# A change to a kernel

A Trainium2 kernel in raw Bass. Each change is traced through the code before it is run; then its result is given, and at the end why.

## The inputs

From the reference program:

~~~python
D_MODEL = 2048
BATCH = 1
SEQ = 256
DEPTH = 1
CONV_WIDTH = D_MODEL // 2
CONV_K = 3
HEAD_DIM = 128
ATTN_WIDTH = D_MODEL // 2
N_HEADS = ATTN_WIDTH // HEAD_DIM
D_FF = 4 * D_MODEL
BLOCK_Q = 128
EPS = 1e-6
SPLIT_SIZES = (CONV_WIDTH, CONV_WIDTH, CONV_WIDTH,
               ATTN_WIDTH, ATTN_WIDTH, ATTN_WIDTH,
               N_HEADS, D_MODEL, D_MODEL)
IN_COLS = sum(SPLIT_SIZES)
SPLIT_POINTS = tuple(int(v) for v in np.cumsum(SPLIT_SIZES)[:-1])
ATTN_WIDTH_2 = D_MODEL // 2
ATTN_HEAD_DIM = 128
N_ATTN_HEADS = ATTN_WIDTH_2 // ATTN_HEAD_DIM
SSM_WIDTH = D_MODEL - ATTN_WIDTH_2
SSM_HEAD_DIM = 64
N_SSM_HEADS = SSM_WIDTH // SSM_HEAD_DIM
N_SSM_GROUPS = 2
SSM_HEADS_PER_GROUP = N_SSM_HEADS // N_SSM_GROUPS
D_STATE = 128
SSM_CONV = 4
SSM_CHUNK = 256
SSM_CONV_CH = SSM_WIDTH + 2 * N_SSM_GROUPS * D_STATE
MOBA_BLOCK = 256
MOBA_TOPK = 3
MOBA_Q_CHUNK = 32
REL_BUCKETS = 32
REL_MAX_DIST = 128
FFN_DIM = 5632
FFN_CONV = 3
_drawn_inputs = setup_inputs
def setup_inputs(seed=0):
    out = dict(first_inputs(seed))
    for name, value in second_inputs(seed + 1).items():
        if name != "x":
            out[name + "_2"] = value
    return out
def setup_inputs(seed=0):
    import zlib
    import numpy as np
    out = dict(_drawn_inputs(seed))
    spreads = {}
    factors = {'g_mix': 2.786,
     'b_gate': 8.0,
     'g_mlp': 3.231,
     'g_final': 2.797,
     'b_ada_2': 3.964,
     'norm_mix_g_2': 3.108,
     'rel_bias_2': 3.818,
     'attn_norm_g_2': 5.19,
     'conv_ssm_b_2': 32.357,
     'd_skip_2': 196.433,
     'ssm_norm_g_2': 5.956,
     'norm_ffn_g_2': 3.938,
     'conv_ffn_b_2': 21.662}
    for name, (base, spread) in spreads.items():
        noise = np.random.default_rng([zlib.crc32(name.encode()), seed]).standard_normal(out[name].shape)
        drawn = base * np.exp(spread * noise) if base else spread * noise
        out[name] = __import__('jax').numpy.asarray(drawn.astype(out[name].dtype))
    for name, factor in factors.items():
        out[name] = (out[name] * factor).astype(out[name].dtype)
    return out
~~~

## The kernel

This version passes the check below. Parts that the changes do not touch are left out, as marked.

~~~python
from collections import namedtuple
from contextlib import ExitStack
import numpy as np
import concourse.bass as bass
from concourse import mybir
from concourse.alu_op_type import AluOpType as ALU
F32 = mybir.dt.float32
F32R = mybir.dt.float32r
ACT = mybir.ActivationFunctionType
AX_X = mybir.AxisListType.X
P = 128
T = 256
D = 2048
NC = D // P
EPS = 1e-6
FAR = -1e30
N_HEADS = 8
# ... lines 18 to 32 left out
REL_W = 384
VEC_SIZES = [("g_mix", 16), ("g_mlp", 16), ("b_gate", 32), ("conv_w", 24), ("b_f", 8), ("g_final", 16),
             ("b_ada", 96), ("g_mix2", 16), ("g_attn", 8), ("ssm_w", 48), ("ssm_b", 12),
             ("dt_bias", 16), ("a_log", 16), ("d_skip", 8), ("g_ssm", 8), ("g_ffn", 16),
             ("ffn_w", 264), ("ffn_b", 88), ("g_out", 16)]
VEC_AT, _n = {}, 0
for _name, _size in VEC_SIZES:
    VEC_AT[_name] = _n
    _n += _size
VEC_N = _n
IDENT_AT, LEOL_AT, ONEGT_AT, MASK_AT, FLIP_AT, CONST_N = 0, 128, 512, 768, 1152, 1280
GROUP1 = 2 * FF_BLOCKS
GROUP2 = 2 * FFN_BLOCKS + NC
STREAM = [("gate", 16), ("conv_in", 16), ("conv_mul", 8), ("v", 8), ("qk", 16), ("gate2", 16), ("branch", 16), ("mix", 16),
          ("ff", FF_GROUPS * GROUP1), ("in2", 24), ("in2_conv", CONV_CH), ("in2_z", 8), ("out2", 16),
          ("ffn", FFN_GROUPS * GROUP2)]
PAIR0, _n = {}, 0
for _name, _size in STREAM:
    PAIR0[_name] = _n
    _n += _size // 2
ADA0 = {"gate": 0, "conv_in": 10, "v": 26, "qk": 32, "mix": 48, "ff": 64}
# ... lines 54 to 57 left out
OUT_PARTS = [(0, 4), (4, 4), (8, 4), (12, 2), (14, 2)]
Z_BLOCKS = 44
CREDIT = 4
Tiles = namedtuple("Tiles", "qs vtok prob probT dec0 dec1")
def build(nc, t):
# ... lines 63 to 70 stand in the diff
                sems[name] = ctx.enter_context(nc.semaphore(name.replace(".", "_")))
            return sems[name]
        U = nc.alloc_sbuf_tensor_at("U", [P, NC, 2 * T], F32R, offset=base)
        G = nc.alloc_sbuf_tensor_at("G", [P, NC, 2, T], F32, offset=base)
        Z = nc.alloc_sbuf_tensor_at("Z", [P, Z_BLOCKS, T], F32, offset=base + NC * 2 * T * 4)
        B = nc.alloc_sbuf_tensor_at("B", [P, NC, 2 * T], F32R, offset=base + NC * 2 * T * 4)
        X = sb("X", [P, NC, T])
        H = sb("H", [P, NC, 2 * T], F32R)
# ... lines 79 to 84 left out
        con = sb("con", [P, CONST_N])
# ... lines 86 to 89 left out
        scratch = sb("scratch", [P, 3072])
        small = sb("small", [P, 496])
# ... lines 92 to 99 left out
        wf_raw = scratch[:, 2816:2944].rearrange("p (k n) -> p k n", k=NC)
        wdt_raw = scratch[:, 2560:2816].rearrange("p (k n) -> p k n", k=NC)
        rel = sb("rel", [REL_BUCKETS + 1, 8])
        relhot = Z[0:REL_BUCKETS + 1, 36:38, :].rearrange("p a t -> p (a t)")[:, 0:REL_W]
        relrow = Z[0:8, 38:40, :].rearrange("p a t -> p (a t)")[:, 0:REL_W]
        bank = [ctx.enter_context(nc.psum_tensor(f"bank{i}", [P, 512], F32)) for i in range(8)]
        std = bank[4][:, T:2 * T]
        ident = con[:, IDENT_AT:IDENT_AT + P]
        LEOL = con[:, LEOL_AT:LEOL_AT + 384]
        LEO, LE = LEOL[:, 0:256], LEOL[:, 0:128]
# ... lines 110 to 115 stand in the diff
        def work(i):
            return scratch[:, i * T:(i + 1) * T]
        half = [work(0), work(1)]
        total = [work(2), work(3)]
        gate_total = [work(2), work(6)]
        wide = [work(4), work(5)]
        narrow_rows = scratch[0:32, 1024:1536]
        conv = [work(6), work(7)]
        half2 = [work(8), work(9)]
        sig = [work(10), work(11)]
        c_sigs = [scratch[:, 1024:2048], scratch[:, 2048:3072]]
# ... lines 127 to 134 stand in the diff
        relb = pair_at(idle, 3328, T)
        ssm_w = pair_at(idle, 3840, 384)
        cbm = pair_at(idle, 4608, 384)
        xd = idle[:, 5376:7424]
# ... lines 139 to 150 left out
        def piece(sp, pair, s, tiles, tile_pair, first=False):
            if not first:
                sp.wait_ge(sem("w_split"), 4 * pair + s + 1)
            cols = tiles.shape[2]
# ... lines 155 to 164 left out
        def cast_high0(act, A, slot):
            act.wait_ge(sem("w_landed%d" % slot), 16)
            A(w_hi[:, slot, :], w_raw[:, slot, :], ACT.Copy).then_inc(sem("w_high"), 1)
# ... lines 168 to 175 left out
        def _(sp):
# ... lines 177 to 186 left out
            sp.dma_start(con[:, :], t["consts"]).then_inc(sem("con_landed"), 16)
            sp.dma_start(wdt_raw[:, :, :], t["w_dt"]).then_inc(sem("wdt_landed"), 16)
            sp.dma_start(rel[0:REL_BUCKETS, :], t["rel_bias"]).then_inc(sem("con_landed"), 16)
            stream(sp, PAIR0["gate"] + 1, 7, t["w_gate"], 1)
            stream(sp, PAIR0["conv_in"], PAIR0["gate2"] - PAIR0["conv_in"], t["w_z"], 0)
            stream(sp, PAIR0["gate2"], 8, t["w_gate"], 8)
            stream(sp, PAIR0["branch"], 8, t["w_branch"], 0)
            stream(sp, PAIR0["mix"], 8, t["w_mix"], 0)
            sp.wait_ge(sem("branch.operand"), 8 + N_HEADS)
# ... lines 196 to 209 left out
        def _(pe):
            def mm(out, lhsT, rhs, start, stop):
                return nc.tensor.matmul(out, lhsT, rhs, start=start, stop=stop, skip_group_check=True)
            def unit(pair, par, buf, chunks, operand=None, operand_base=0, two_banks=False, between=None):
                cut = FIRST_CHUNKS if chunks == NC else (chunks + 1) // 2
                pe.wait_ge(sem("bank_read"), 2 * pair + par + 1)
                for h, (k0, n) in enumerate(((0, cut), (cut, chunks - cut))):
                    if h and between:
                        between()
                    pe.wait_ge(sem("w_split"), CREDIT + 4 * pair + 2 * par + h + 1)
                    dst = bank[2 * h + par] if two_banks else bank[par]
                    def high(c):
                        start = c == 0 and (h == 0 or two_banks)
                        return mm(dst[:, :], w_hi[:, 2 * par + h, c * P:(c + 1) * P], buf[:, k0 + c, :], start, False)
                    def low(c):
                        stop = c == n - 1 and (h == 1 or two_banks)
                        return mm(dst[:, T:2 * T], w_lo[:, 2 * par + h, c * P:(c + 1) * P], buf[:, k0 + c, 0:T], False, stop)
                    for c in range(n):
                        if par == 0 and operand and c % 2 == 0:
                            pe.wait_ge(sem(operand), operand_base + k0 + min(c + 2, n))
                        if c % 2 == 0:
                            high(c)
                            end = low(c)
                        else:
                            low(c)
                            end = high(c)
                    end.then_inc(sem("piece_used"), 1)
            def pair_of_units(pair, *args, **kwargs):
                for par in range(2):
                    unit(pair, par, *args, **kwargs)
            def pair_high_first(pair, operand_base):
                for par in range(2):
                    pe.wait_ge(sem("bank_read"), 2 * pair + par + 1)
                for k in range(NC):
# ... lines 244 to 247 left out
                    for par in range(2):
                        mm(bank[par][:, 0:T], w_hi[:, 2 * par + h, lhs], H[:, k, 0:T], k == 0, False)
                        mm(bank[par][:, T:2 * T], w_lo[:, 2 * par + h, lhs], H[:, k, 0:T], False, False)
                for k in range(NC):
                    h, lhs = k // FIRST_CHUNKS, slice(k % FIRST_CHUNKS * P, (k % FIRST_CHUNKS + 1) * P)
                    pe.wait_ge(sem("h_ready"), operand_base + k + 1)
                    for par in range(2):
                        end = mm(bank[par][:, T:2 * T], w_hi[:, 2 * par + h, lhs], H[:, k, T:2 * T], False, k == NC - 1)
# ... lines 256 to 259 left out
            def sum_squares(name, source=None):
# ... lines 261 to 267 left out
                mm(out[:, 0:T], ones[:, :], squares, True, True).then_inc(sem("norm.summed"), 1)
            pair_of_units(PAIR0["gate"], H, NC, "h_ready", CHUNKS["h1"])
            pair_of_units(PAIR0["gate"] + 1, H, NC)
            pe.wait_ge(sem("ones_ready"), 1)
            sum_squares("n1")
            for b in range(2):
                last = mm(bank[6][:, b:b + 1], ss[:, b * P:(b + 1) * P], ones[:, 0:1], b == 0, True)
            last.then_inc(sem("n1.tok"), 1)
            with pe.Fori(2, 8) as i:
                pair_of_units(PAIR0["gate"] + i, H, NC)
            def narrow(w, rows, nth):
                pe.wait_ge(sem("wn_split"), nth)
                for k in range(NC):
                    last = mm(bank[5][0:rows, :], w[:, k, :], H[:, k, :], k == 0, k == NC - 1)
                last.then_inc(sem("soft.rows"), 1)
            def turn_narrow(heads, nth):
                pe.wait_ge(sem("soft.copied"), nth)
                pe.wait_ge(sem("sel_ready"), 2)
                sel = small[0:2 * heads, SEL_AT[heads]:SEL_AT[heads] + heads]
                for b in range(2):
                    out = bank[4][:, b * heads:(b + 1) * heads]
                    mm(out, narrow_rows[0:2 * heads, b * P:(b + 1) * P], sel, b == 0, False)
                    last = mm(out, narrow_rows[0:heads, T + b * P:T + (b + 1) * P], sel[0:heads, :], False, True)
                last.then_inc(sem("soft.logits"), 1)
            narrow(wf, 16, 1)
            pair_of_units(PAIR0["conv_in"], H, NC)
# ... lines 294 to 304 stand in the diff
                    if h >= 2:
                        pe.wait_ge(sem(name + ".exps"), 2 * h - 2)
                    q, k = tl.qs[h % 2], zb(k0 + k_step * h)
# ... lines 308 to 318 stand in the diff
                        last = mm(s[:, 128:384], flip, relb[h % 2], False, True)
                    last.then_inc(sem(name + ".scores"), 1)
                    v = zb(v0 + h)
                    if h >= 2:
                        pe.wait_ge(sem(name + ".v_copied"), h - 1)
                    for b in range(2):
                        last = nc.tensor.transpose(bank[4 + h % 2][:, b * P:(b + 1) * P], v[:, b * P:(b + 1) * P], ident)
                    last.then_inc(sem(name + ".v_turned"), 1)
                def turn_probs(h):
# ... lines 328 to 330 left out
                    for b in range(3):
                        last = nc.tensor.transpose(bank[6][:, b * P:(b + 1) * P], tl.prob[h % 2][:, b * P:(b + 1) * P], ident)
                    last.then_inc(sem(name + ".p_turned"), 1)
                def mix(h):
                    pe.wait_ge(sem(name + ".v_copied"), h + 1)
                    pe.wait_ge(sem(name + ".p_copied"), h + 1)
                    if h:
                        pe.wait_ge(sem(out_sem), out0 + h)
                    mm(bank[7][:, 0:256], tl.vtok[h % 2][:, 0:128], tl.probT[h % 2][:, 0:256], True, False)
# ... lines 340 to 345 stand in the diff
                        scores(h + 1)
                    turn_probs(h)
# ... lines 348 to 354 stand in the diff
            with pe.Fori(0, 8) as i:
                pair_of_units(PAIR0["mix"] + i, U, NC, "merged")
            unit(PAIR0["ff"], 0, H, NC, "h_ready", CHUNKS["h2"])
            sum_squares("n2")
            unit(PAIR0["ff"], 1, H, NC)
            def ff1(g, first=0):
                with pe.Fori(first, 8) as i:
                    pair_of_units(PAIR0["ff"] + 16 * g + i, H, NC)
            def ff2(g):
                with pe.Fori(0, 8) as i:
                    pair_of_units(PAIR0["ff"] + 16 * g + 8 + i, U, NC, "ff.u_ready", 16 * g)
# ... lines 366 to 371 left out
            pe.wait_ge(sem("con_landed"), 32)
            pe.wait_ge(sem("rel_ones"), 1)
            mm(bank[6][0:8, 0:REL_W], rel[:, :], relhot, True, True).then_inc(sem("rel_made"), 1)
# ... lines 375 to 377 left out
            with pe.Fori(1, 6) as i:
                pair_of_units(PAIR0["in2"] + i, H, NC)
            narrow(wdt, 32, 2)
            pair_of_units(PAIR0["in2"] + 6, H, NC)
            turn_narrow(16, 2)
            with pe.Fori(7, 12) as i:
                pair_of_units(PAIR0["in2"] + i, H, NC)
            attention("at2", at2, 1, 8, 16, False, lambda h, par: unit(PAIR0["in2_conv"] + h, par, H, NC), "at2.out", 0)
            def z_unit(u):
                unit(PAIR0["in2_z"] + u // 2, u % 2, H, NC)
            pe.wait_ge(sem("in2_conv.out"), CONV_CH)
            for grp in range(2):
                b_, c_ = zb(40 + grp), zb(42 + grp)
                mm(bank[2 + grp][:, 0:256], b_[:, 0:128], c_, True, False)
                mm(bank[2 + grp][:, 256:384], b_[:, 128:256], c_[:, 128:256], False, True).then_inc(sem("cb_ready"), 1)
            for n in range(4):
# ... lines 394 to 398 left out
                for j in range(4):
                    last = nc.tensor.transpose(bank[4 + n % 2][:, j * P:(j + 1) * P],
                                               zb(32 + 4 * q + j)[:, b * P:(b + 1) * P], ident)
                last.then_inc(sem("xs_turned"), 1)
            def decays(h):
                pe.wait_ge(sem("ssm.decay_ready"), 2 * h + 2)
# ... lines 405 to 409 left out
                mm(s[:, 0:256], GT, at2.dec0[h % 2], True, False)
                mm(s[:, 128:256], ones[:, :], at2.dec1[h % 2], False, False)
                mm(s[:, 256:384], GT, at2.dec1[h % 2], False, True).then_inc(sem("ssm.decays"), 1)
            def outputs(h):
                j, rows = h // 2, 64 * (h % 2)
# ... lines 415 to 417 left out
                o = bank[6 + j % 2][rows:rows + 64, 0:256]
                o2 = bank[6 + j % 2][rows:rows + 64, 128:256]
                w = ssm_w[h % 2]
                mm(o, xd[:, h * 64:(h + 1) * 64], w[:, 0:256], True, False)
                mm(o2, xd[:, 1024 + h * 64:1024 + (h + 1) * 64], w[:, 256:384], False, True).then_inc(sem("ssm.out"), 1)
# ... lines 423 to 450 left out
        def _(act):
            A = nc.scalar.activation
            def cast_high(pair, par, h):
# ... lines 454 to 456 left out
                A(w_hi[:, slot, :], w_raw[:, slot, :], ACT.Copy).then_inc(sem("w_high"), 1)
            def load_sqrt():
                A(small[:, 16:17], epsb[:, 0:1], ACT.Sqrt)
            def load_sigmoid():
                A(small[:, 16:17], V("g_mix"), ACT.Sigmoid)
            def load_ada(chunk, slot):
                act.wait_ge(sem("ada_acc"), chunk)
                act.dma_start(ada_w[:, slot, :], t["w_ada"][bass.ds(chunk, 1)].rearrange("a p c -> (a p) c"))\
                    .then_inc(sem("ada_landed%d" % slot), 16)
            def take_half(pair, par, scale=1.0):
                act.wait_ge(sem("piece_used"), CREDIT + 4 * pair + 2 * par + 2)
                A(half[par], bank[par][:, T:2 * T], ACT.Copy, scale=scale).then_inc(sem("halves"), 1)
            def root(name, count=D, src=bank[4], eps=0):
                act.wait_ge(sem("norm.summed"), NTH[name])
# ... lines 471 to 477 left out
            def first_chunks(i):
                act.wait_ge(sem("x_landed%d" % i), 16)
                for k in range(4 * i, 4 * i + 4):
                    A(H[:, k, 0:T], X[:, k, :], ACT.Copy, scale=V("g_mix", k)).then_inc(sem("h_high"), 1)
# ... lines 482 to 492 left out
            def plain(pair, par, chunk=None, ahead=True):
                take_half(pair, par)
                cast_high(pair + 1, par, 0)
                cast_high(pair + 1, par, 1)
                if chunk is not None and ahead:
                    load_ada(chunk + 2, par)
            for par in range(2):
                plain(PAIR0["gate"], par)
                square(2 * par)
                square(2 * par + 1)
            for par in range(2):
                plain(PAIR0["gate"] + 1, par)
            root("n1")
            act.wait_ge(sem("n1.tok"), 1)
            A(small[:, 0:2], bank[6][:, 0:2], ACT.Sqrt, bias=epsb[:, 0:1], scale=1.0 / D).then_inc(sem("n1.stdtok"), 1)
            act.wait_ge(sem("vec_landed"), 16)
            act.wait_ge(sem("ada_credit"), 1)
            load_ada(ADA0["gate"], 0)
            load_ada(ADA0["gate"] + 1, 1)
            c_sigmoid(0)
            act.wait_ge(sem("wf_landed"), 16)
            A(wf[:, :, 0:8], wf_raw, ACT.Copy).then_inc(sem("wn_high"), 1)
            for par in range(2):
                plain(PAIR0["gate"] + 2, par)
            with act.Fori(0, 5) as i:
                for par in range(2):
                    plain(PAIR0["gate"] + 3 + i, par, ADA0["gate"] + 2 * i + par)
            def copy_narrow(rows, nth):
                act.wait_ge(sem("soft.rows"), nth)
                A(narrow_rows[0:rows, :], bank[5][0:rows, :], ACT.Copy).then_inc(sem("soft.copied"), 1)
            copy_narrow(16, 1)
            act.wait_ge(sem("wdt_landed"), 16)
            A(wdt[:, :, 0:16], wdt_raw, ACT.Copy).then_inc(sem("wn_high"), 1)
            for i in range(2):
                for par in range(2):
                    plain(PAIR0["conv_in"] + i, par, ADA0["conv_in"] + 2 * i + par)
                    if 2 * i + par == 2:
                        act.wait_ge(sem("soft.nabs"), 1)
# ... lines 531 to 539 stand in the diff
                    act.wait_ge(sem("conv_mul.y"), 2 * i + par + 1)
                    act.sem_inc(sem("wait_over"), 1)
                    A(ob(B, 2 * i + par, 0), wide[par], ACT.Copy).then_inc(sem("conv_mul.high"), 1)
            with act.Fori(0, 3) as i:
                for par in range(2):
                    plain(PAIR0["v"] + i, par, ADA0["v"] + 2 * i + par)
            for par in range(2):
                plain(PAIR0["v"] + 3, par)
# ... lines 548 to 556 stand in the diff
                    A(tl.qs[h % 2], zb(q0 + q_step * h), ACT.Copy, scale=HEAD_SCALE).then_inc(sem(name + ".q_scaled"), 1)
                def copy_values(h):
                    act.wait_ge(sem(name + ".v_turned"), h + 1)
                    if h >= 2:
                        act.wait_ge(sem(name + ".mixed"), h - 1)
                    A(tl.vtok[h % 2], bank[4 + h % 2][:, 0:256], ACT.Copy).then_inc(sem(name + ".v_copied"), 1)
                def exps(h):
                    act.wait_ge(sem(name + ".maxes"), 2 * h + 2)
                    if h >= 2:
                        act.wait_ge(sem(name + ".p_turned"), h - 1)
                    for b, (lo, up) in enumerate(((0, 128), (128, 384))):
                        c = 128 + 2 * h + b
                        A(tl.prob[h % 2][:, lo:up], bank[2 + h % 2][:, lo:up], ACT.Exp, bias=small[:, c:c + 1],
                          accum_out=small[:, c + 16:c + 17]).then_inc(sem(name + ".exps"), 1)
                def copy_probs(h):
                    act.wait_ge(sem(name + ".p_turned"), h + 1)
                    if h >= 2:
                        act.wait_ge(sem(name + ".mixed"), h - 1)
                    A(tl.probT[h % 2], bank[6][:, 0:384], ACT.Copy).then_inc(sem(name + ".p_copied"), 1)
                def high(h):
                    act.wait_ge(sem(name + ".mixed"), h + 1)
                    if out_high:
                        A(ob(B, 8 + h, 0), bank[7][:, 0:256], ACT.Copy).then_inc(sem(name + ".high"), 1)
# ... lines 580 to 585 stand in the diff
                    if h + 1 < N_HEADS:
                        scale_q(h + 1)
                    if h:
                        high(h - 1)
                    fill(h, 0)
                    if h + 1 < N_HEADS:
                        copy_values(h + 1)
                    copy_probs(h)
                    if h + 1 < N_HEADS:
# ... lines 595 to 603 stand in the diff
            load_sigmoid()
            with act.Fori(0, 8) as i:
                for par in range(2):
                    pair, m = PAIR0["branch"] + i, 2 * i + par
                    act.wait_ge(sem("branch.gated"), 2 * m + 2)
# ... lines 609 to 611 left out
                    A(half[par], bank[par][:, T:2 * T], ACT.Copy).then_inc(sem("halves_b"), 1)
                    A(half2[par], bank[2 + par][:, T:2 * T], ACT.Copy).then_inc(sem("halves_b"), 1)
# ... lines 614 to 617 left out
                    A(ob(U, m, 0), conv[par], ACT.Copy).then_inc(sem("merged_high"), 1)
            c_sigmoid(1)
            with act.Fori(0, 8) as i:
                for par in range(2):
# ... lines 622 to 626 left out
                    A(ob(H, m, 0), xb(m), ACT.Copy, scale=V("g_mlp", m)).then_inc(sem("h_high"), 1)
                    A(wide[par], xb(m), ACT.Square).then_inc(sem("mix.squared"), 1)
                    load_ada(ADA0["mix"] + m + 2, par)
# ... lines 630 to 638 left out
            def ff2_unit(pair, par, m, block, chunk, squares=False, last=False):
                if last:
                    cast_high(pair + 1, par, 0)
                take_half(pair, par)
                if not last:
# ... lines 644 to 649 left out
                if last:
# ... lines 651 to 653 left out
            def ff_group(g, final):
                pair = PAIR0["ff"] + 16 * g
                with act.Fori(0, 8) as i:
                    for par in range(2):
                        ff1_unit(pair + i, par, 16 * g + 2 * i + par, 2 * i + par, ADA0["ff"] + 32 * g + 2 * i + par)
                with act.Fori(0, 7 if final else 8) as i:
                    for par in range(2):
                        ff2_unit(pair + 8 + i, par, 16 * g + 2 * i + par, 2 * i + par, ADA0["ff"] + 32 * g + 16 + 2 * i + par, final)
# ... lines 662 to 667 left out
            for k in range(NC):
                act.wait_ge(sem("normed"), k + 1)
                A(H[:, k, 0:T], zb(16 + k), ACT.Identity, bias=mod[:, k:k + 1]).then_inc(sem("h_high"), 1)
# ... lines 671 to 675 left out
            for i in range(6, 8):
                for par in range(2):
                    plain(PAIR0["in2"] + i, par)
                    if i == 7 and par == 0:
                        A(small[:, 480:496], V("a_log", 0, 16), ACT.Exp).then_inc(sem("a_exp"), 1)
                        act.wait_ge(sem("soft.nabs"), 2)
                        A(small[:, 224:256], small[:, 256:288], ACT.Exp).then_inc(sem("soft.exp"), 1)
                        act.wait_ge(sem("soft.exp"), 2)
                        A(small[:, 288:320], small[:, 224:256], ACT.Ln, bias=1.0).then_inc(sem("soft.ln"), 1)
# ... lines 685 to 693 left out
            def z_sigmoid(grp):
                act.wait_ge(sem("bank_read"), 2 + 2 * PAIR0["in2_z"] + 4 * grp + 4)
                A(adaf[:, 1024 * grp:1024 * grp + 1024], zb(24 + 4 * grp, 4), ACT.Sigmoid).then_inc(sem("z_sig"), 1)
            def norm_high(k):
                act.wait_ge(sem("normed"), NC + k + 1)
                A(H[:, k, 0:T], work(4 + k % 4), ACT.Copy).then_inc(sem("h_high"), 1)
# ... lines 700 to 707 left out
            for h in range(SSM_HEADS):
# ... lines 709 to 711 left out
                A(at2.prob[h % 2], bank[2 + h % 2][:, 0:384], ACT.Exp).then_inc(sem("ssm.exp"), 1)
# ... lines 713 to 729 left out
            def gated_unit(name, pair, par, m, block, gate, squares, ahead=True, last=False):
# ... lines 731 to 736 left out
                if squares:
                    act.wait_ge(sem(name + ".x"), m + 1)
                    A(wide[par], xb(block), ACT.Square).then_inc(sem(name + ".squared"), 1)
                    if name == "down":
                        A(zb(block), xb(block), ACT.Copy, scale=V("g_out", block)).then_inc(sem("down.gained"), 1)
# ... lines 742 to 749 left out
            for k in range(NC):
                act.wait_ge(sem("normed"), 2 * NC + k + 1)
                A(H[:, k, 0:T], zb(16 + k), ACT.Identity, bias=mod[:, 48 + k:49 + k]).then_inc(sem("h_high"), 1)
            def ffn_group(g, final):
                pair = PAIR0["ffn"] + 19 * g
                load_sigmoid()
                with act.Fori(0, FFN_BLOCKS) as i:
# ... lines 757 to 764 left out
                    A(ob(U, i, 0), wide[0], ACT.Copy).then_inc(sem("u_high"), 1)
# ... lines 766 to 780 left out
        def _(dve):
            v = nc.vector
            TT, STT, TS = v.tensor_tensor, v.scalar_tensor_tensor, v.tensor_scalar
            links = [0]
            def link(ins):
                links[0] += 1
                ins.then_inc(sem("dve_link"), 1)
                dve.wait_ge(sem("dve_link"), links[0])
# ... lines 789 to 801 left out
            def add_ada(chunk, row, par):
                dve.wait_ge(sem("ada_landed%d" % par), turn_value(chunk, par))
                STT(ada_w[:, par, :], ada_w[:, par, :], 1.0, c_rows[row], ALU.mult, ALU.mult,
                    accum_out=ada_sum[:, bass.ds(chunk, 1)]).then_inc(sem("ada_acc"), 1)
# ... lines 806 to 821 left out
            dve.sem_inc(sem("ada_acc"), 1)
            dve.sem_inc(sem("ada_credit"), 1)
            dve.wait_ge(sem("gain_landed"), 16)
            def first_low(i):
                dve.wait_ge(sem("w_high"), i + 1)
                TT(w_lo[:, i, :], w_raw[:, i, :], w_hi[:, i, :].bitcast(F32), ALU.subtract).then_inc(sem("w_split"), 1)
            for i in range(4):
                for k in range(4 * i, 4 * i + 4):
                    dve.wait_ge(sem("h_high"), k + 1)
                    STT(H[:, k, T:2 * T], X[:, k, :], V("g_mix", k), H[:, k, 0:T].bitcast(F32), ALU.mult, ALU.subtract)\
# ... lines 832 to 848 left out
            def add_squares(n, size, other):
                dve.wait_ge(sem("x_squares"), n)
                link(TT(zb(0, size), zb(0, size), zb(other, size), ALU.add))
# ... lines 852 to 865 left out
            TT(first_gates, first_gates, R[:, :].unsqueeze(1).to_broadcast([P, 4, T]), ALU.mult)\
                .then_inc(sem("gate.out"), 4)
            link(TT(R_squared, R[:, :], R[:, :], ALU.mult))
# ... lines 869 to 871 left out
            link(v.reciprocal(small[:, 2:4], small[:, 0:2]))
            dve.wait_ge(sem("wn_high"), 1)
            TT(wf[:, :, 8:16], wf_raw, wf[:, :, 0:8].bitcast(F32), ALU.subtract).then_inc(sem("wn_split"), 1)
            silu_row(0)
            with dve.Fori(0, 5) as i:
                for par in range(2):
                    plain_normed("gate", PAIR0["gate"] + 3 + i, par, flat(G[:, bass.ds(i + 3, 1), par, :]),
                                 ADA0["gate"] + 2 * i + par)
            y, nabs, l = small[:, 48:64], small[:, 80:96], small[:, 96:112]
            logf = small[:, 112:128]
            def conv_in_unit(i, par):
                m = 2 * i + par
                plain_normed("conv_in", PAIR0["conv_in"] + i, par, zb(m), ADA0["conv_in"] + m,
                             scale=R_squared if par else R[:, :])
            dve.wait_ge(sem("con_landed"), 32)
            for heads in (8, 16):
# ... lines 888 to 893 stand in the diff
                conv_in_unit(0, par)
            dve.wait_ge(sem("soft.logits"), 1)
            for b in range(2):
                s = slice(8 * b, 8 * b + 8)
                link(STT(y[:, s], bank[4][:, s], small[:, 2 + b:3 + b], V("b_f", 0, 8), ALU.mult, ALU.add))
            STT(nabs, y, -1.0, y, ALU.mult, ALU.min).then_inc(sem("soft.nabs"), 1)
            for par in range(2):
# ... lines 901 to 909 stand in the diff
                    n = add_halves(pair, par, total[par])
                    split_low(pair + 1, par, 0)
                    dve.wait_ge(sem("bank_read"), n)
                    TT(total[par], total[par], zb(2 * m + 1), ALU.mult).then_inc(sem("conv_mul.u"), 1)
                    dve.wait_ge(sem("conv_mul.u"), m + 1)
                    u = total[par]
                    TS(conv[par], u, V("conv_w", 16 + m), None, ALU.mult).then_inc(sem("tap"), 1)
# ... lines 917 to 926 left out
                    TT(ob(B, m, 1), wide[par], ob(B, m, 0).bitcast(F32), ALU.subtract).then_inc(sem("branch.operand"), 1)
            with dve.Fori(0, 3) as i:
                for par in range(2):
                    m = 2 * i + par
                    plain_normed("v", PAIR0["v"] + i, par, zb(32 + m), ADA0["v"] + m)
            for par in range(2):
                plain_normed("v", PAIR0["v"] + 3, par, zb(38 + par))
            with dve.Fori(0, 8) as i:
                for par in range(2):
                    m = 2 * i + par
                    plain_normed("qk", PAIR0["qk"] + i, par, zb(16 + m), ADA0["qk"] + m)
            def decay_operands(name, tl, h, a0, a1):
                TS(tl.dec0[h % 2], LEO, a0, None, ALU.mult).then_inc(sem(name + ".decay_ready"), 1)
                TS(tl.dec1[h % 2], LE, a1, None, ALU.mult).then_inc(sem(name + ".decay_ready"), 1)
            def attention(name, tl, decay, fill, out_sem):
                def maxes(h):
                    dve.wait_ge(sem(name + ".scores"), h + 1)
                    for b, (lo, up) in enumerate(((0, 128), (128, 384))):
# ... lines 945 to 952 stand in the diff
                    link(v.reciprocal(small[:, c + 16:c + 18], small[:, c:c + 2]))
                    for b, (lo, up) in enumerate(((0, 128), (128, 384))):
                        TS(tl.prob[h % 2][:, lo:up], tl.prob[h % 2][:, lo:up], small[:, c + 16 + b:c + 17 + b], None, ALU.mult)\
                            .then_inc(sem(name + ".probs"), 1)
                def finish(h):
                    if decay:
                        dve.wait_ge(sem(name + ".high"), h + 1)
                        TT(ob(B, 8 + h, 1), bank[7][:, 0:256], ob(B, 8 + h, 0).bitcast(F32), ALU.subtract)\
                            .then_inc(sem(out_sem), 1)
                    else:
                        dve.wait_ge(sem(name + ".squared"), h + 1)
                        v.tensor_copy(zb(h), bank[7][:, 0:256]).then_inc(sem(out_sem), 1)
                        if h:
                            dve.wait_ge(sem("na.ss"), h)
# ... lines 967 to 975 stand in the diff
                    if h:
                        finish(h - 1)
                    fill(h, 0)
                    if h + 1 < N_HEADS:
                        maxes(h + 1)
                        normalise(h + 1)
                    fill(h, 1)
                finish(N_HEADS - 1)
            dve.wait_ge(sem("con_landed"), 32)
            attention("at1", at1, True, lambda h, par: plain_normed(
                "gate", PAIR0["gate2"] + h, par, flat(G[:, 8 + h:9 + h, par, :]), total=gate_total), "branch.operand")
            dve.sem_inc(sem("branch.gated"), 4)
            with dve.Fori(0, 8) as i:
                for par in range(2):
                    pair, m = PAIR0["branch"] + i, 2 * i + par
                    dve.wait_ge(sem("halves_b"), 2 * m + 2)
                    TT(total[par], bank[par][:, 0:T], half[par], ALU.add).then_inc(sem("branch.sum"), 1)
# ... lines 993 to 995 left out
                    dve.wait_ge(sem("branch.sum"), m + 1)
                    dve.wait_ge(sem("bank_read"), 2 + 2 * pair + par + 1)
                    TT(total[par], total[par], sig[par], ALU.mult).then_inc(sem("branch.gated"), 1)
                    TT(conv[par], conv[par], wide[par], ALU.mult).then_inc(sem("branch.gated"), 1)
                    dve.wait_ge(sem("branch.gated"), 4 + 2 * m + 2)
# ... lines 1001 to 1003 left out
                    TT(ob(U, m, 1), conv[par], ob(U, m, 0).bitcast(F32), ALU.subtract).then_inc(sem("merged"), 1)
# ... lines 1005 to 1018 left out
            with dve.Fori(0, 8) as i:
                for par in range(2):
                    pair, m = PAIR0["mix"] + i, 2 * i + par
                    add_ada(ADA0["mix"] + m, 0, par)
# ... lines 1023 to 1029 left out
                    STT(ob(H, m, 1), xb(m), V("g_mlp", m), ob(H, m, 0).bitcast(F32), ALU.mult, ALU.subtract)\
# ... lines 1031 to 1034 left out
            def ff_group(g, final):
                pair = PAIR0["ff"] + 16 * g
                with dve.Fori(0, 8) as i:
                    for par in range(2):
                        u = 2 * i + par
                        m = 16 * g + u
                        add_ada(ADA0["ff"] + 32 * g + u, int(g > 0), par)
# ... lines 1042 to 1046 left out
                        TT(ob(U, u, 1), conv[par], ob(U, u, 0).bitcast(F32), ALU.subtract).then_inc(sem("ff.u_ready"), 1)
# ... lines 1048 to 1081 left out
            dve.wait_ge(sem("ada_acc"), 1 + 2 * ADA_BLOCKS)
# ... lines 1083 to 1089 left out
            def modulated(gain, shift, chunks, normed):
                for k in range(NC):
                    STT(zb(16 + k), xb(k), gain[:, k:k + 1], R[:, :], ALU.mult, ALU.mult).then_inc(sem("normed"), 1)
                for k in range(NC):
                    dve.wait_ge(sem("h_high"), chunks + k + 1)
                    dve.wait_ge(sem("normed"), normed + k + 1)
                    STT(H[:, k, T:2 * T], zb(16 + k), mod[:, shift + k:shift + k + 1], H[:, k, 0:T].bitcast(F32),
                        ALU.add, ALU.subtract).then_inc(sem("h_ready"), 1)
# ... lines 1098 to 1137 left out
            def conv_unit(pair, par, m):
# ... lines 1139 to 1142 left out
                TS(conv[par], u, V("ssm_w", 36 + m), V("ssm_b", m), ALU.mult, ALU.add).then_inc(sem("tap"), 1)
# ... lines 1144 to 1159 left out
            dve.wait_ge(sem("na.ss"), N_HEADS)
# ... lines 1161 to 1181 left out
            def low_chunk(k):
                dve.wait_ge(sem("h_high"), CHUNKS["h4"] + k + 1)
                dve.wait_ge(sem("normed"), NC + k + 1)
                TT(H[:, k, T:2 * T], work(4 + k % 4), H[:, k, 0:T].bitcast(F32), ALU.subtract).then_inc(sem("h_ready"), 1)
# ... lines 1186 to 1188 left out
            for n in range(4):
# ... lines 1190 to 1199 left out
                TT(out, src, d_.unsqueeze(2).to_broadcast([P, 8, 64]), ALU.mult).then_inc(sem("xdt_ready"), 1)
            dve.wait_ge(sem("cb_masked"), 2)
            for h in range(SSM_HEADS):
# ... lines 1203 to 1205 left out
                TT(ssm_w[h % 2], at2.prob[h % 2], cbm[h // 8], ALU.mult).then_inc(sem("ssm.weights"), 1)
# ... lines 1207 to 1268 left out
            def ffn_conv(pair, par, m, n):
                dve.wait_ge(sem("bank_read"), n)
                u = total[par]
                TS(conv[par], u, V("ffn_w", 176 + m), V("ffn_b", m), ALU.mult, ALU.add).then_inc(sem("tap"), 1)
# ... lines 1273 to 1278 left out
            def ffn_group(g, final):
                pair = PAIR0["ffn"] + 19 * g
                with dve.Fori(0, FFN_BLOCKS) as i:
# ... lines 1282 to 1296 left out
                    TT(ob(U, i, 1), wide[0], ob(U, i, 0).bitcast(F32), ALU.subtract).then_inc(sem("ffn.u_ready"), 1)
# ... lines 1298 to 1317 left out
        def _(pool):
# ... lines 1319 to 1321 left out
            for h in range(N_HEADS):
                if h >= 2:
                    pool.wait_ge(sem("at2.scores"), h - 1)
                rows = bass.AP(t["rel_rows"].tensor, h * REL_W, [[1, P], [1, 256]])
                pool.dma_start(relb[h % 2], rows).then_inc(sem("relb_landed%d" % (h % 2)), 16)
def make_constants():
    t_ = np.arange(P)
    ident = np.eye(P)
# ... lines 1330 to 1333 left out
    con = np.concatenate([ident, le, one, le, one, gt, causal, 0 * one, causal, ident[:, ::-1]], 1)
# ... lines 1335 to 1402 left out
def kernel(**a):
# ... lines 1404 to 1412 left out
    t["rel_rows"] = nc.dram_tensor("rel_rows", (N_HEADS, REL_W), F32, kind="Internal").ap()
# ... lines 1414 to 1417 left out
~~~

## The check

Each version is built for the chip and then run in the instruction-level simulator with its race detector on. The run must end, and the outputs must be finite and agree with the reference within bounds. A version can fail by a data race, a semaphore race, a deadlock, NaN or inf, wrong values, a read of memory that it has not written, or a refusal by the build. The simulator fills memory that was never written with NaN and refuses most reads of bytes that still belong to an earlier tile.

## Change 1, to the kernel above

~~~diff
--- before.py
+++ after.py
@@ -63,8 +63,12 @@
     with ExitStack() as ctx:
         base = (nc.sbuf_base + 31) // 32 * 32
         ctx.enter_context(nc.sbuf_tensor("arena", [P, NC * 2 * T + Z_BLOCKS * T + 8], F32))
+        placed = {}
         def sb(name, shape, dt=F32):
+            placed[name] = (nc.sbuf_base + 31) // 32 * 32
             return ctx.enter_context(nc.sbuf_tensor(name, shape, dt))
+        def rounded(name, shape, over, at):
+            return nc.alloc_sbuf_tensor_at(name, shape, F32R, offset=placed[over] + 4 * at)
         sems = {}
         def sem(name):
             if name not in sems:
@@ -110,6 +114,7 @@
         ONEGT = con[:, ONEGT_AT:ONEGT_AT + 256]
         GT = ONEGT[:, 128:256]
         MASK = con[:, MASK_AT:MASK_AT + 384]
+        ident_r, MASK_r = rounded("ident_r", [P, P], "con", IDENT_AT), rounded("mask_r", [P, 384], "con", MASK_AT)
         flip = con[:, FLIP_AT:FLIP_AT + P]
         def V(name, i=0, n=1):
             return vec[:, bass.ds(VEC_AT[name] + i, n)]
@@ -127,8 +132,11 @@
         adaf = ada_w[:, :, :].rearrange("p a b -> p (a b)")
         def pair_at(area, col, size):
             return [area[:, col:col + size], area[:, col + size:col + 2 * size]]
-        at1 = Tiles(qs=pair_at(adaf, 768, T), vtok=pair_at(adaf, 1280, T), prob=pair_at(scratch, 2048, 384),
-                    probT=pair_at(scratch, 768, 384), dec0=pair_at(adaf, 0, 256), dec1=pair_at(adaf, 512, 128))
+        at1 = Tiles(qs=pair_at(scratch, 1792, T), vtok=pair_at(adaf, 1280, T), prob=pair_at(adaf, 0, 384),
+                    probT=pair_at(scratch, 768, 384), dec0=None, dec1=None)
+        log_cols = scratch[:, 2944:3024].rearrange("p (b n) -> p b n", b=2)
+        decay_rows = rounded("decay_rows", [40, 384], "scratch", 2560)
+        decay_pick = rounded("decay_pick", [40, 8], "small", 440)
         idle = G[:, :, :, :].rearrange("p a b t -> p (a b t)")
         at2 = Tiles(qs=pair_at(idle, 0, T), vtok=pair_at(idle, 512, T), prob=pair_at(idle, 1024, 384),
                     probT=pair_at(idle, 1792, 384), dec0=pair_at(idle, 2560, 256), dec1=pair_at(idle, 3072, 128))
@@ -294,11 +302,15 @@
             turn_narrow(8, 1)
             with pe.Fori(1, 8) as i:
                 pair_of_units(PAIR0["conv_in"] + i, H, NC)
+            pe.wait_ge(sem("f.log_cols"), 2)
+            mm(bank[5][0:40, 0:128], log_cols[:, 0, :], LE, True, False)
+            mm(bank[5][0:40, 128:384], log_cols[:, 0, :], LEO, False, False)
+            mm(bank[5][0:40, 256:384], log_cols[:, 1, :], LE, False, True).then_inc(sem("f.summed"), 1)
             with pe.Fori(0, 8) as i:
                 pair_of_units(PAIR0["conv_mul"] + i, H, NC)
-            with pe.Fori(0, 8) as i:
+            with pe.Fori(0, 7) as i:
                 pair_of_units(PAIR0["qk"] + i, H, NC)
-            def attention(name, tl, k_step, k0, v0, decay, fill, out_sem, out0):
+            def attention(name, tl, k_step, k0, v0, decay, fill, out_sem, out0, ahead=None):
                 def scores(h):
                     s = bank[2 + h % 2]
                     pe.wait_ge(sem(name + ".q_scaled"), h + 1)
@@ -308,11 +320,10 @@
                     mm(s[:, 0:128], q[:, 0:128], k[:, 0:128], True, False)
                     mm(s[:, 128:384], q[:, 128:256], k, False, False)
                     if decay:
-                        pe.wait_ge(sem(name + ".decay_ready"), 2 * h + 2)
-                        mm(s[:, 0:128], tl.dec0[h % 2][:, 0:128], GT, False, False)
-                        mm(s[:, 128:256], tl.dec0[h % 2][:, 128:256], GT, False, False)
-                        mm(s[:, 128:384], tl.dec1[h % 2], ONEGT, False, False)
-                        last = mm(s[:, 0:384], ident, MASK, False, True)
+                        pe.wait_ge(sem("con_rounded"), 2)
+                        pe.wait_ge(sem("f.rows"), 1)
+                        mm(s[:, 0:384], decay_pick[:, h:h + 1].to_broadcast([40, P]), decay_rows[:, :], False, False)
+                        last = mm(s[:, 0:384], ident_r[:, :], MASK_r[:, :], False, True)
                     else:
                         pe.wait_ge(sem("relb_landed%d" % (h % 2)), 16 * (h // 2 + 1))
                         mm(s[:, 0:128], flip, relb[h % 2][:, 128:256], False, False)
@@ -340,6 +351,8 @@
                     mm(bank[7][:, 128:256], tl.vtok[h % 2][:, 128:256], tl.probT[h % 2][:, 256:384], False, True)\
                         .then_inc(sem(name + ".mixed"), 1)
                 scores(0)
+                if ahead:
+                    ahead()
                 for h in range(N_HEADS):
                     fill(h, 0)
                     if h + 1 < N_HEADS:
@@ -348,7 +361,8 @@
                     fill(h, 1)
                     mix(h)
             pe.wait_ge(sem("con_landed"), 32)
-            attention("at1", at1, 2, 17, 32, True, lambda h, par: unit(PAIR0["gate2"] + h, par, H, NC), "branch.operand", 8)
+            attention("at1", at1, 2, 17, 32, True, lambda h, par: unit(PAIR0["gate2"] + h, par, H, NC), "branch.operand", 8,
+                      ahead=lambda: pair_of_units(PAIR0["qk"] + 7, H, NC))
             pair_of_units(PAIR0["branch"], B, NC, "branch.operand", two_banks=True)
             with pe.Fori(1, 8) as i:
                 pair_of_units(PAIR0["branch"] + i, B, NC, two_banks=True)
@@ -531,9 +545,15 @@
                         A(small[:, 64:80], small[:, 80:96], ACT.Exp).then_inc(sem("soft.exp"), 1)
                         act.wait_ge(sem("soft.exp"), 1)
                         A(small[:, 96:112], small[:, 64:80], ACT.Ln, bias=1.0).then_inc(sem("soft.ln"), 1)
+            act.wait_ge(sem("con_landed"), 32)
+            act.wait_ge(sem("sel_ready"), 4)
+            A(ident_r[:, :], ident, ACT.Copy).then_inc(sem("con_rounded"), 1)
+            A(MASK_r[:, :], MASK, ACT.Copy).then_inc(sem("con_rounded"), 1)
             with act.Fori(2, 8) as i:
                 for par in range(2):
                     plain(PAIR0["conv_in"] + i, par, ADA0["conv_in"] + 2 * i + par)
+            act.wait_ge(sem("f.summed"), 1)
+            A(decay_rows[:, :], bank[5][0:40, 0:384], ACT.Copy).then_inc(sem("f.rows_high"), 1)
             with act.Fori(0, 4) as i:
                 for par in range(2):
                     plain(PAIR0["conv_mul"] + i, par)
@@ -548,9 +568,7 @@
             with act.Fori(0, 7) as i:
                 for par in range(2):
                     plain(PAIR0["qk"] + i, par, ADA0["qk"] + 2 * i + par)
-            for par in range(2):
-                plain(PAIR0["qk"] + 7, par, ADA0["qk"] + 14 + par, ahead=False)
-            def attention(name, tl, q0, q_step, out_high, fill):
+            def attention(name, tl, q0, q_step, out_high, fill, ahead=None):
                 def scale_q(h):
                     if h >= 2:
                         act.wait_ge(sem(name + ".scores"), h - 1)
@@ -580,6 +598,8 @@
                     else:
                         A(zb(8 + h), bank[7][:, 0:256], ACT.Square).then_inc(sem(name + ".squared"), 1)
                 scale_q(0)
+                if ahead:
+                    ahead()
                 copy_values(0)
                 exps(0)
                 for h in range(N_HEADS):
@@ -595,9 +615,14 @@
                         exps(h + 1)
                     fill(h, 1)
                 high(N_HEADS - 1)
-            act.wait_ge(sem("qk.out"), 16)
+            def last_keys():
+                for par in range(2):
+                    plain(PAIR0["qk"] + 7, par, ADA0["qk"] + 14 + par, ahead=False)
+                act.wait_ge(sem("ada_acc"), 1 + ADA0["qk"] + 16)
+                act.wait_ge(sem("qk.out"), 16)
+            act.wait_ge(sem("qk.out"), 2)
             act.wait_ge(sem("v.out"), 8)
-            attention("at1", at1, 16, 2, True, lambda h, par: plain(PAIR0["gate2"] + h, par))
+            attention("at1", at1, 16, 2, True, lambda h, par: plain(PAIR0["gate2"] + h, par), ahead=last_keys)
             load_c_row(act, 1)
             load_ada(ADA0["mix"], 0)
             load_ada(ADA0["mix"] + 1, 1)
@@ -888,6 +913,8 @@
                 at = SEL_AT[heads]
                 TT(small[0:2 * heads, at:at + heads], ident[0:2 * heads, 0:heads], ident[0:2 * heads, heads:2 * heads], ALU.add)\
                     .then_inc(sem("sel_ready"), 1)
+            TS(decay_pick[0:32, :], ident[0:32, 0:8], -1.0, None, ALU.mult).then_inc(sem("sel_ready"), 1)
+            TS(decay_pick[32:40, :], ident[32:40, 32:40], -1.0, None, ALU.mult).then_inc(sem("sel_ready"), 1)
             dve.wait_ge(sem("wn_high"), 2)
             TT(wdt[:, :, 16:32], wdt_raw, wdt[:, :, 0:16].bitcast(F32), ALU.subtract).then_inc(sem("wn_split"), 1)
             for par in range(2):
@@ -901,9 +928,15 @@
                 conv_in_unit(1, par)
             dve.wait_ge(sem("soft.ln"), 1)
             link(STT(logf, y, 0.0, l, ALU.min, ALU.subtract))
+            link(v.memset(log_cols, 0.0))
+            for at in (0, 32):
+                v.tensor_copy(log_cols[:, :, at:at + 8], logf.rearrange("p (b h) -> p b h", b=2)).then_inc(sem("f.log_cols"), 1)
             with dve.Fori(2, 8) as i:
                 for par in range(2):
                     conv_in_unit(i, par)
+            dve.wait_ge(sem("f.rows_high"), 1)
+            TT(decay_rows[32:40, :], bank[5][32:40, 0:384], decay_rows[32:40, :].bitcast(F32), ALU.subtract)\
+                .then_inc(sem("f.rows"), 1)
             with dve.Fori(0, 4) as i:
                 for par in range(2):
                     pair, m = PAIR0["conv_mul"] + i, 2 * i + par
@@ -945,8 +978,6 @@
                         c = 128 + 2 * h + b
                         v.tensor_reduce(small[:, c:c + 1], bank[2 + h % 2][:, lo:up], AX_X, ALU.max, negate=True)\
                             .then_inc(sem(name + ".maxes"), 1)
-                    if decay and h + 2 < N_HEADS:
-                        decay_operands(name, tl, h + 2, logf[:, h + 2:h + 3], logf[:, 8 + h + 2:9 + h + 2])
                 def normalise(h):
                     dve.wait_ge(sem(name + ".exps"), 2 * h + 2)
                     c = 144 + 2 * h
@@ -967,9 +998,6 @@
                             TT(ss[:, :], ss[:, :], zb(8 + h), ALU.add).then_inc(sem("na.ss"), 1)
                         else:
                             v.tensor_copy(ss[:, :], zb(8)).then_inc(sem("na.ss"), 1)
-                if decay:
-                    for h in range(2):
-                        decay_operands(name, tl, h, logf[:, h:h + 1], logf[:, 8 + h:9 + h])
                 maxes(0)
                 normalise(0)
                 for h in range(N_HEADS):
~~~

### Trace

1. The diff, hunk by hunk.
   - `placed` and `rounded` record sbuf offsets and make F32R tensors over existing bytes.
   - `ident_r` and `MASK_r` alias `con` at 0 and 768.
   - `at1` moves `qs` to scratch 1792:2304 and `prob` to adaf 0:768, and drops `dec0`/`dec1`. New: `log_cols` (scratch 2944:3024), `decay_rows` (2560:2944, 40 rows), `decay_pick` (small 440:448).
   - PE: three matmuls into bank 5, `f.log_cols`, `f.summed`; the qk loop is cut to 7 pairs; the decay products are replaced; `ahead` runs pair 7 after `scores(0)`.
   - ACT: rounds `ident` and `MASK`, copies `decay_rows`, runs `last_keys`.
   - DVE: `decay_pick`, `log_cols`, the low half of `decay_rows`; `decay_operands` removed from at1.

2. Aliases. `placed[name]` rounds `nc.sbuf_base` up to 32, the same expression the kernel uses for `base` under `arena`. The views placed inside `arena` already rely on it. `con` (1280 columns, 5120 bytes) and `small` (1984 bytes) are multiples of 32. `rounded` adds 4 bytes per column, so `decay_rows` starts at scratch column 2560.

3. Does the new algebra match? Before, `dec0` against `GT` summed logf[k] over key < k <= q, that is F[q] - F[key]. Now `decay_pick` gives -F[key]. F[q] is constant along a query's row and cancels in the softmax.
   Columns 0:128 of bank 5 hold the block 0 prefix sums. Columns 128:384 take `log_cols[:, 0]` against LEO = (le, one), giving F and then the block 0 total. Columns 256:384 add block 1's prefix. This matches the score layout: key block 0 for the first query block, then both key blocks for the second.

4. Accumulation flags on bank 5: the first matmul has start True on rows 0:40. The Trainium skill's PSUM page says this clears the bits over the whole bank in each quadrant touched, here partitions 0-63. The second matmul overwrites 128:384 and the third adds on 256:384, as wanted. In `scores`, the first start clears the bank, the second matmul overwrites 128:384, and both F32R matmuls accumulate on 0:384.

5. Rows 8..31 of the 40: are they ever unwritten? `link(v.memset(log_cols, 0.0))` zeroes all 80 columns, then both copies fill 0:8 and 32:40. F is therefore finite on all 40 rows, and ACT writes all 40 rows of `decay_rows`. `decay_pick[0:32, :]` comes from `ident[0:32, 0:8]` (rows 8..31 minus zero) and rows 32..39 from `ident[32:40, 32:40]`. Every element has a writer. For h = 5 the product is -(high row 5 + low row 37).

6. Operands: starts at partitions 0 and 32 are quadrant starts. The DVE subtraction has one PSUM input and one SBUF input, so the one-PSUM-input rule holds. The F32R matmul has K = 40, N = 384, within 512 columns. The stationary operand repeats a column with step 0 along the free dimension; partitions still come from dim 0.

7. Bank 5 order. The narrow rows were read by `copy_narrow(16, 1)`, which raises `soft.copied`; `turn_narrow(8, 1)` waited for it before the new matmuls. ACT reads after `f.summed`, DVE after `f.rows_high`. The next writer is the v transpose of `scores(1)`, issued after `scores(0)` waited `f.rows`. No collision remains.

8. Bytes under `decay_rows`. `wdt_raw` occupies 2560:2816 and `wf_raw` 2816:2944. DVE's `TT(wdt...)` reads precede its `log_cols` writes, and ACT's copy follows `f.summed`, which follows those. ACT's own reads of them raise `wn_high`, which DVE waits for before `f.log_cols`, so they too are behind `f.summed`. The at1 sets `qs` 1792:2304 and `probT` 768:1536 do not reach 2560. `sig` and `half2` are next written in branch, after `high(7)` has waited `.mixed` 8.

9. In-place rounding of `con`. DVE readers of ident are the two SEL sums and two `decay_pick` writes, counts 1..4 of `sel_ready`; ACT waits for 4. PE first needs ident in at1's transposes, after `con_rounded` 2. LE lies at 128:512, untouched. Ident is exact under rounding, and MASK stays 0 or a huge negative number. `decay_pick` reaches PE through `sel_ready` 4, then `con_rounded` 2. PE's older wait at 2 is met by the first two increments of the same in-order queue.

10. `prob` and `vtok` now share adaf with the ada slots. Can `exps(0)` or `copy_values(0)` overtake `add_ada`? Chunk c done leaves `ada_acc` at c + 2 (initial 1). qk's last chunk is 32 + 15 = 47, giving 49. `last_keys` waits `1 + 32 + 16` = 49 before both. The last loads, i = 6, fetch chunks 46 and 47. Mix chunks 48 and 49 load only after `high(7)`, when the transposes and mixes are complete.

11. `qs[0]` lies on `conv[1]` (work 7). ACT writes it after `qk.out` 2, which DVE raises after all its conv_mul work. `gate_total[1]` is work 6, ending at 1792. Pair 7 still uses `total[1]` = work 3, inside `probT`; ACT writes `probT` only after `qk.out` 16. Reuse of `qs` at h = 2 waits `.scores` 1, and at h = 7 waits 6.

12. Head 0 before pair 7: q is zb(16), k zb(17), units 0 and 1, covered by `qk.out` 2. ACT also waits `v.out` 8 for zb(32). Head 7 uses zb(30) and zb(31), units 14 and 15, and `scale_q(1)` onwards follow `qk.out` 16.

13. Deadlock? PE at `scores(0)` needs `q_scaled` 1, which ACT raises before `ahead`; `con_rounded` and `f.rows` come from earlier points. PE then runs pair 7, ACT's `last_keys` takes its halves, and DVE's eighth trip raises `qk.out` to 16. DVE reaches `maxes(0)` afterwards, with `.scores` already 1. Earlier, PE's `f.log_cols` is raised before DVE's conv_in loop; ACT's `f.summed` wait follows its own conv_in loop, and DVE's `f.rows_high` follows its loop. No cycle appears. The weight stream keeps its order: qk 7 still precedes gate2.

14. Removed waits: `at1.decay_ready` leaves with both its increments and its reads. `decay_operands` remains for the SSM section, and `at2` keeps `dec0` and `dec1`.

15. Open point: SEL_AT and other owners of small 440:448 are in left-out lines. The printed uses (0:128, 128:176, 224:320, 480:496) do not meet it.

16. Weighing: the riskiest new access is at1.prob in adaf against the ada traffic, closed by `act.wait_ge(sem("ada_acc"), 1 + ADA0["qk"] + 16)`. No fault follows from the printed lines; the residue is the unseen layout of `small` and the step-0 stationary operand at build. The forecast is a pass.

Verdict before the run: it passes the check (chance of passing: 83 in 100).

### Result

The version read memory that it had not written, or went out of bounds.

~~~text
RuntimeError: Attempt to read data for sbuf tensor con (id: 18) accessed memory that's potentially conflicting with
  - ident_r_53 (line 71, 
~~~

## Trying a fix

The message, cut after "line 71, ", says that a read through `con` met bytes held by `ident_r`; line 71 is the `return` in `rounded`. ACT's `A(ident_r[:, :], ident, ACT.Copy)` writes columns 0:128 of `con` through the new tensor. PE waits for `con_rounded` 2 in `scores(0)`, then transposes v with `ident`, still a view of `con`. Step 9 ordered the events but missed that the bytes had changed owner. The line that adds `ident_r` over `con` sets it off. `turn_probs` and the later transposes of `zb(32 + 4 * q + j)` carry the same slip. `MASK` is read only by its rounding copy. A repair must make PE read the identity through its last writer. Binding the name once in PE's function covers every transpose and keeps the float32 type.

~~~diff
--- before.py
+++ after.py
@@ -217,4 +217,5 @@
         @block.tensor
         def _(pe):
+            ident = ident_r[:, :].bitcast(F32)
             def mm(out, lhsT, rhs, start, stop):
                 return nc.tensor.matmul(out, lhsT, rhs, start=start, stop=stop, skip_group_check=True)
~~~

Every printed PE use of `ident` comes after `con_rounded` 2, so the bytes belong to `ident_r` by then, and zeros and ones survive rounding. DVE and ACT read the old view only before the rounding write. The bitcast back to F32 has printed precedent in `w_hi` and `B`. The new risks are a left-out PE use before rounding, and a later fault in at1 or in the unseen users of `small` that this one hid. Neither is indicated by the printed lines, so a pass is likely. Chance of passing: 82 in 100.

The patched version passed the check.

The run confirms that the refused reads were PE's reads of the identity under the name `con`. The patch changes only that name: same bytes, instructions and waits, so it quiets the check and cures nothing a chip would meet (the patched version was not run on a chip). It gives up no overlap and no part of the change. A bitcast of `ident_r` in each transpose call would do as well.

## Why change 1 failed

The rule that decides comes from the check: it refuses most reads of bytes that belong to another tile, whatever the order and the values. Before the change, the printed lines wrote `con` only by its DMA and read it only under its own name, so no other tensor could own those bytes.

By the code a chip would be unharmed, though this was not run: PE waits for `con_rounded` 2 before those transposes, and zeros and ones survive rounding, so the bytes are the same. Only the checker objects.

The trace in hindsight. Step 9 went wrong. It noted the deciding read, "PE first needs ident in at1's transposes, after `con_rounded` 2", and closed it on order and on "Ident is exact under rounding". It did not ask whether the check lets one name read what another name last wrote, though the check states the refusal and the `ident` argument of the transposes is printed.

Step 2 checked the addresses only and cited other overlaid views as support. An overlay passes this check only if each read that the check judges uses the name that last wrote the bytes, a condition it did not test.

Step 16 then named `at1.prob` as the riskiest access, which was not what failed. Its "No fault follows from the printed lines" was false, since both the overlay and the later reads of `ident` are printed.

The `MASK` half of step 9 stands: no printed `con` read of `MASK` follows its rounding. Its "LE lies at 128:512" gives the columns of `LEOL`; `LE` is 128:256, and the rounding touches neither. The recounted figures of steps 8, 10 and 11 (scratch columns, `ada_acc` 49, `qs` at work 7) hold.

To carry over. When a change lays a second tensor name over live bytes and writes them through it, list every read under the old name that comes before the old name writes those bytes again. Correct order and identical values do not satisfy this checker.
